# Transformer layer: two paged attentions, gated projection, routed 16-expert MoE

A Trainium2 kernel in Tile, and a series of changes to it. Each change is traced through the code, then its result is given.

The kernel projects 288 token rows through `w_in`, runs a stick-breaking and a softmax attention over prompt and paged caches, gates and projects the results, and routes the rows to 16 experts. `Driver` interleaves dense matmul generators with delayed streams, so the order in which instructions are traced is the order of the generator steps. The expert phase treats experts in 8 pairs: `fetch` gathers a pair's rows from `x2_d` by indices in `inv`, `turn` transposes them into `xeT`, `up` and `down` run the expert and add its output into `x2`. Rows beyond `CAP` are handled by the `tc.If(cnt > CAP)` branch with its own pool `ov`. Slots and semaphores come from the tile framework, which orders each access against the earlier traced accesses of the same tile that it conflicts with.

## The inputs

The reference program's inputs, by name, type and shape:

~~~text
x_prompt: float32 [1, 256, 1024]
x_sample: float32 [8, 4, 1024]
cache_sb_k: float32 [1, 20, 128, 8, 64]
cache_sb_v: float32 [1, 20, 128, 8, 64]
cache_moba_k: float32 [1, 20, 128, 8, 64]
cache_moba_v: float32 [1, 20, 128, 8, 64]
page_table: int32 [8, 2]
g_mix: float32 [1, 1024]
w_in: float32 [1, 1024, 5120]
w_proj_sb: float32 [1, 512, 1024]
w_proj_moba: float32 [1, 512, 1024]
w_out: float32 [1, 1024, 1024]
g_ffn: float32 [1, 1024]
w_router_group: float32 [1, 1024, 4]
b_router_group: float32 [1, 4]
w_router_expert: float32 [1, 1024, 16]
b_router_expert: float32 [1, 16]
w_expert_gate: float32 [1, 16, 1024, 256]
w_expert_up: float32 [1, 16, 1024, 256]
w_expert_down: float32 [1, 16, 256, 1024]
g_final: float32 [1024]
~~~

## The kernel

This version passes the check below. Parts that the changes do not touch are left out, as marked.

~~~python
from collections import deque
import numpy as np
import concourse.bass as bass
import concourse.tile as tile
from concourse import mybir
F32 = mybir.dt.float32
F32R = mybir.dt.float32r
BF16 = mybir.dt.bfloat16
I32 = mybir.dt.int32
AF = mybir.ActivationFunctionType
ALU = mybir.AluOpType
AX = mybir.AxisListType
PSUM = bass.MemoryType.PSUM
DRAM = bass.MemoryType.DRAM
D = 1024
NP_, NS = 256, 32
NT = NP_ + NS
NB, NQ = 8, 4
NH, HD = 8, 64
PAGE = 128
NPHYS = 20
NE, FE = 16, 256
CAP = 64
EPS = 1e-6
NEG = -1e30
TW = (128, 128, 32)
def const_blob():
    p = np.arange(128)
    cols = {}
    cols["ident"] = np.eye(128)
    cols["strict"] = np.where(p[None, :] < p[:, None], 0.0, NEG)
    cols["incl"] = np.where(p[None, :] <= p[:, None], 0.0, NEG)
    b, q = p // 32, p % 4
    c = np.arange(32)
    for g in range(2):
        same = (c[None, :] // 4) == (b[:, None] + 4 * g)
        cols[f"ns{g}"] = np.where(same & (c[None, :] % 4 < q[:, None]), 0.0, NEG)
        cols[f"ni{g}"] = np.where(same & (c[None, :] % 4 <= q[:, None]), 0.0, NEG)
    half = 8
    inv = np.float32(500000.0) ** (-np.arange(half, dtype=np.float32) / np.float32(half))
    for t in range(3):
        pos = (t * 128 + p if t < 2 else NP_ + p % 4).astype(np.float32)
        ang = (pos[:, None] * inv[None, :].astype(np.float32)).astype(np.float32)
        co, si = np.cos(ang), np.sin(ang)
        cols[f"rope{t}"] = np.concatenate([co, co, -si, si], axis=1)
    cols["mask8"] = (np.arange(8)[None, :] == (p[:, None] % 32) // 4)
    cols["sel"] = (np.arange(16)[None, :] == (b * 4 + q)[:, None])
    cols["tri"] = (p[:, None] < p[None, :])
    cols["tok"] = np.concatenate([np.stack([p, np.full(128, t), np.ones(128)], axis=1) for t in range(3)], axis=1)
    cols["pid2"] = p[:, None] % 64
    cols["io64"] = np.tile(1 + np.arange(64)[None, :], (128, 1))
    cols["g4"] = np.tile(np.arange(16)[None, :] // 4, (128, 1))
    cols["io16"] = np.tile(np.arange(16)[None, :], (128, 1))
    at, parts, off = {}, [], 0
    for k, v in cols.items():
        v = np.asarray(v, np.float32)
        at[k] = (off, off + v.shape[1])
        off += v.shape[1]
        parts.append(v)
    return np.ascontiguousarray(np.concatenate(parts, axis=1)), at
BLOB, AT = const_blob()
TC_ARGS = {"schedule_with_timeline_sim": True}
RINGS = (4, 2, 2)
class Driver:
    def __init__(self):
        self.now = 0.0
        self.dense = deque()
        self.streams = []
    def spawn(self, gen, delay=0.0):
        self.streams.append([self.now + delay, gen])
    def add(self, gen):
        self.dense.append(gen)
    def step_dense(self):
        while self.dense:
            try:
                self.now += next(self.dense[0])
                return True
            except StopIteration:
                self.dense.popleft()
        return False
    def run(self, drain_dense=True):
        while True:
            for st in self.streams:
                if st[0] <= self.now:
# ... lines 85 to 90 left out
                    break
            else:
                if not self.streams and not drain_dense:
                    return
# ... lines 95 to 99 left out
def build(tc, I, O):
    nc = tc.nc
    V = nc.vector
    mm = nc.tensor.matmul
    cst = tc.alloc_tile_pool(name="cst", bufs=1)
    wp = tc.alloc_tile_pool(name="wp", bufs=3)
    gx = tc.alloc_tile_pool(name="gx", bufs=1)
    gy = tc.alloc_tile_pool(name="gy", bufs=1)
    at = tc.alloc_tile_pool(name="at", bufs=1)
    ps = tc.alloc_tile_pool(name="ps", bufs=4, space=PSUM)
    dr = tc.alloc_tile_pool(name="dr", bufs=1, space=DRAM)
# ... lines 111 to 113 left out
    x2_d = dr.tile([NT, D + 4], F32, name="x2_d")
    NBUF = {"mm": 2, "at": 4, "ss": 1, "po": 1}
    def P(tag, name):
        return ps.tile([128, 512], F32, tag=tag, name=name, bufs=NBUF[tag])
    drv = Driver()
    xs = [at.tile([128, D], F32, tag="pg", name=f"xs{t}", bufs=5) for t in range(3)]
    blob = cst.tile([128, BLOB.shape[1]], F32, name="blob")
    gmix = cst.tile([128, 8], F32, name="gmix")
    ptb = cst.tile([128, 16], I32, name="ptb")
    nc.sync.dma_start(xs[0], I["x_prompt"][0:128, :])
    nc.scalar.dma_start(blob[:, 0:128], I["blob"][:, 0:128])
    nc.sync.dma_start(xs[1], I["x_prompt"][128:256, :])
    nc.scalar.dma_start(gmix, I["g_mix"].rearrange("(k p) -> p k", p=128))
    nc.sync.dma_start(xs[2][0:32], I["x_sample"])
    nc.scalar.dma_start(ptb, I["page_table"][None, :].broadcast_to([128, 16]))
    nc.scalar.dma_start(blob[:, 128:], I["blob"][:, 128:])
    def cc(name):
        a, b = AT[name]
        return blob[:, a:b]
    ident = cc("ident")
    bfc = cst.tile([128, 128 * 3 + 32 * 4], BF16, name="bfc")
# ... lines 135 to 138 left out
    rst1 = cst.tile([128, 128 + NT], F32, name="rst1")
    nc.gpsimd.memset(rst1, 1.0)
    nc.gpsimd.memset(rst1[:, 127:128], 0.0)
    rst, ones = rst1[:, 0:384], rst1[:, 128:128 + NT]
    epst = cst.tile([128, 1], F32, name="epst")
    V.memset(epst, EPS)
    st = cst.tile([128, 3, 4], F32, name="st")
    def rstd_of(ss, out, n):
        nc.scalar.activation(out, ss, AF.Ln, bias=epst[:n], scale=1.0 / D)
        nc.scalar.activation(out, out, AF.Exp, scale=-0.5)
    xT = gx.tile([128, 8, NT], F32, name="xT")
    xTh = gy.tile([128, 8, NT], F32R, tag="th", name="xTh")
    xTl = gy.tile([128, 8, NT], F32R, tag="tl", name="xTl")
    rb = cst.tile([128, NT], F32, name="rb")
    rb8 = cst.tile([128, NT], F32, name="rb8")
    xsrc = [xs[0], xs[1], xs[2][0:32]]
    raw_x = []
    for i in range(6):
        kk, t = divmod(i, 3)
        n = TW[t]
        cols = slice(t * 128, t * 128 + n)
        ks = slice(4 * kk, 4 * kk + 4)
        pt = P(("at", "at", "at", "at", "ss", "po")[i], f"xt{t}_{kk}")
        pv = pt[:, 0:4 * n].rearrange("p (k t) -> p k t", k=4)
        for k in range(4):
            nc.tensor.transpose(pv[:, k, :], xsrc[t][:, (4 * kk + k) * 128:(4 * kk + k + 1) * 128], ident[:n, :n])
        xg = at.tile([128, 4, 128], F32, tag="KT", name=f"xg{t}_{kk}", bufs=4)
        V.tensor_mul(xg[:, :, 0:n], pv, gmix[:, ks, None].broadcast_to([128, 4, n]))
        nc.scalar.copy(xTh[:, ks, cols], xg[:, :, 0:n])
        eng = nc.gpsimd if t == 0 else V
        eng.tensor_sub(xTl[:, ks, cols], xg[:, :, 0:n], xTh[:, ks, cols].bitcast(F32))
        raw_x.append((ks, cols, pv))
    pidx = cst.tile([128, NB], I32, name="pidx")
    for g in range(2):
        hs = slice(64 * g, 64 * g + 64)
        i = nc.gpsimd.tensor_scalar(pidx[hs], ptb[hs, g::2], float(PAGE // 2), cc("pid2")[hs], op0=ALU.mult, op1=ALU.add)
        tc.keep_in_program_order(i)
    tc.keep_in_program_order(nc.gpsimd.tensor_copy(bfc, blob[:, AT["ident"][0]:AT["ni1"][1]]))
    junk = at.tile([128, D], F32, tag="pg", name="junk", bufs=5)
    for t in range(3):
        n = TW[t]
        nc.scalar.activation(junk[:n], xsrc[t], AF.Square, accum_out=st[:n, t, 0:1])
        rstd_of(st[:n, t, 0:1], st[:n, t, 1:2], n)
    def bcast_rstd():
        pt = P("at", "rb")
        for t in range(3):
            n = TW[t]
            dg = at.tile([128, 128], F32, tag="t1", name=f"dg{t}", bufs=2)
            V.tensor_scalar_mul(dg[:n, 0:n], ident[:n, 0:n], st[:n, t, 1:2])
            mm(pt[:, t * 128:t * 128 + n], ones[:n, 0:128], dg[:n, 0:n], start=True, stop=True)
        nc.scalar.copy(rb, pt[:, 0:NT])
        V.tensor_scalar_mul(rb8, rb, 0.125)
    raws, ring_after = {}, {}
    def raw(key, src, shape=(8, 256)):
        if key not in raws:
            t = wp.tile([128, *shape], F32, tag="raw", name=f"raw{key}")
            if key == "i2":
                for hf in range(2):
                    nc.sync.dma_start(t[:, :, hf * 128:(hf + 1) * 128], src[:, :, hf * 128:(hf + 1) * 128])
            else:
                load = nc.sync.dma_start(t, src)
                if key in ring_after:
                    with tc.issue_after(load.ins):
                        ring_loads(ring_after[key])
            raws[key] = t
        return raws[key]
    def split(src, name, shape=(8, 128)):
        h = wp.tile([128, *shape], F32R, tag="wh", name=f"h{name}")
        nc.scalar.copy(h, src)
        l = wp.tile([128, *shape], F32R, tag="wl", name=f"l{name}")
        V.tensor_sub(l, src, h.bitcast(F32))
        return h, l
    def held(h, l, mh, ml, o):
        n = len(mh)
        for k in range(n):
            mm(o, h[:, k, :], mh[k], start=(k == 0), stop=False)
            mm(o, h[:, k, :], ml[k], start=False, stop=False)
            mm(o, l[:, k, :], mh[k], start=False, stop=(k == n - 1))
            yield 370.0
    def ks_of(t, n):
        return [t[:, k, :] for k in range(n)]
    w_in = I["w_in"].rearrange("(k p) c -> p k c", p=128)
    def g1(ct, fin):
        c = ct // 2
        r = raw(f"i{c}", w_in[:, :, c * 256:(c + 1) * 256])
        h, l = split(r[:, :, (ct % 2) * 128:(ct % 2) * 128 + 128], f"i{ct}")
        pt = P("mm", f"g{ct}")
        yield from held(h, l, ks_of(xTh, 8), ks_of(xTl, 8), pt[:, 0:NT])
        fin(pt[:, 0:NT])
    oT = [gy.tile([128, 4, NT], F32, name=f"oT{x}") for x in range(2)]
    gates = {}
    pad = []
    for i in range(3):
        t = at.tile([128, 384], F32, name=f"pad{i}")
        nc.gpsimd.memset(t[:, NT:384], 0.0)
        pad.append(t)
    npad = [0]
    S = [dict(), dict()]
    for x in range(2):
        S[x]["kT"] = at.tile([128, 4, NT], F32, tag="kT", name=f"kT{x}", bufs=2)
        S[x]["qT"] = at.tile([128, 4, NT], F32, tag="qT", name=f"qT{x}", bufs=2)
        S[x]["vn"] = at.tile([128, 3, 512], F32, tag="vn", name=f"vn{x}", bufs=2)
        S[x]["left"] = 12
    names = [("p_sbk", "p_sbv", "s_sbk", "s_sbv"), ("p_mk", "p_mv", "s_mk", "s_mv")]
    def store(dp, ds, j, nt):
        js = slice(j * 128, (j + 1) * 128)
        nc.sync.dma_start(O[dp].rearrange("(t p) c -> p t c", p=128)[:, :, js], nt[:, 0:2, :])
        nc.sync.dma_start(O[ds][:, js], nt[0:32, 2, :])
    def done(x):
        S[x]["left"] -= 1
        if S[x]["left"] == 0:
            drv.spawn(prompt_attn(x))
            start_sample(x)
    def start_sample(x):
        if S[x]["left"] or (x == 1 and "through" not in S[0]):
            return
        Qb = at.tile([128, 4, NB, NH, NQ], F32, tag="Qb", name=f"Qb{x}")
        nc.gpsimd.memset(Qb, 0.0)
        for j in range(4):
            for s in range(2):
                nc.gpsimd.tensor_copy(Qb[64 * s:64 * s + 64, j, :, 2 * j + s, :],
                                      S[x]["qT"][64 * s:64 * s + 64, j, 256:NT].rearrange("p (b q) -> p b q", q=NQ))
        S[x]["Qb"] = Qb
        drv.spawn(sample_attn(x), 2000)
    def to_nat(src, name):
        pt = P("at", f"nt{name}")
        pv = pt[:, 0:384].rearrange("p (t c) -> p t c", t=3)
        for t in range(3):
            nc.tensor.transpose(pv[:, t, :], src[:, t * 128:(t + 1) * 128], ident)
        return pv
    def k_plain(x, j):
        kT = S[x]["kT"]
        pt = P("at", f"ntk{x}{j}")
        pv = pt[:, 0:384].rearrange("p (t c) -> p t c", t=3)
        for t in range(3):
            nc.tensor.transpose(pv[:TW[t], t, :], kT[:, j, t * 128:t * 128 + TW[t]], ident)
        nt = at.tile([128, 3, 128], F32, tag="nat", name=f"nk{x}{j}", bufs=4)
        nc.any.tensor_copy(nt[:, 0:2, :], pv[:, 0:2, :])
        nc.any.tensor_copy(nt[0:32, 2, :], pv[0:32, 2, :])
        store(names[x][0], names[x][2], j, nt)
        done(x)
        yield 270.0, 0.0
    def v_plain(x, j, src):
        pv = to_nat(src, f"v{x}{j}")
        vn = S[x]["vn"][:, :, j * 128:(j + 1) * 128]
        nc.any.tensor_copy(vn, pv)
        store(names[x][1], names[x][3], j, vn)
        done(x)
        yield 330.0, 0.0
# ... lines 288 to 290 left out
    def roped(x, j, src, isq):
        pv = to_nat(src, f"r{isq}{j}")
        nt = at.tile([128, 3, 128], F32, tag="nat", name=f"nr{isq}{j}", bufs=4)
        nc.any.tensor_copy(nt, pv)
        v = nt.rearrange("p t (h d) -> p t h d", d=HD)
        a = at.tile([128, 3, 2, 16], F32, tag="ra", name=f"ra{isq}{j}", bufs=2)
        b = at.tile([128, 3, 2, 16], F32, tag="rb", name=f"rb{isq}{j}", bufs=2)
        G = nc.vector
# ... lines 299 to 315 left out
    def next_pad():
        npad[0] += 1
        return pad[npad[0] % 3]
    def fin_k0(j):
        def fin(o):
            V.tensor_mul(S[0]["kT"][:, j, :], o, rb)
            drv.spawn(k_plain(0, j), 1000)
        return fin
    def fin_q0(j):
        def fin(o):
            V.tensor_mul(S[0]["qT"][:, j, :], o, rb8)
            done(0)
        return fin
    def fin_v(x, j):
        def fin(o):
            t = next_pad()
            V.tensor_mul(t[:, 0:NT], o, rb)
            drv.spawn(v_plain(x, j, t), 1000)
        return fin
    def fin_r(x, j, isq):
        def fin(o):
            t = next_pad()
            V.tensor_mul(t[:, 0:NT], o, rb)
            drv.spawn(roped(x, j, t, isq), 1000)
        return fin
    def fin_g(i):
        def fin(o):
            g = gx.tile([128, NT], F32, tag="g", name=f"gate{i}", bufs=18)
            V.tensor_mul(g, o, rb)
            gates[i] = g
        return fin
    def soft_sb(sc, w, resets, name):
        t = at.tile([128, 384], F32, tag="t1", name=f"t1{name}", bufs=2)
        nc.scalar.activation(t[:, :w], sc, AF.Abs)
        nc.scalar.activation(t[:, :w], t[:, :w], AF.Exp, scale=-1.0)
        nc.scalar.activation(t[:, :w], t[:, :w], AF.Ln, bias=1.0)
        s = at.tile([128, 384], F32, tag="t2", name=f"t2{name}", bufs=3)
        V.scalar_tensor_tensor(s[:, :w], sc, 0.0, t[:, :w], op0=ALU.max, op1=ALU.add)
        V.tensor_tensor_scan(out=t[:, :w][:, ::-1], data0=resets[:, ::-1], data1=s[:, :w][:, ::-1],
                             initial=0.0, op0=ALU.mult, op1=ALU.add)
        V.tensor_sub(s[:, :w], sc, t[:, :w])
        nc.scalar.activation(s[:, :w], s[:, :w], AF.Exp)
        return s
    last_exp = {}
    def soft_mx(sc, segs, name):
        s = at.tile([128, 384], F32, tag="t2", name=f"p{name}", bufs=3)
        m = at.tile([128, 4], F32, tag="m", name=f"m{name}", bufs=4)
        for i, (a, b) in enumerate(segs):
            V.tensor_reduce(m[:, i:i + 1], sc[:, a:b], axis=AX.X, op=ALU.max, negate=True)
            last_exp[name[0] == "s"] = nc.scalar.activation(s[:, a:b], sc[:, a:b], AF.Exp, bias=m[:, i:i + 1],
                                                            accum_out=m[:, 2 + i:3 + i])
        ns = len(segs)
        V.reciprocal(m[:, 2:2 + ns], m[:, 2:2 + ns])
        for i, (a, b) in enumerate(segs):
            V.tensor_scalar_mul(s[:, a:b], s[:, a:b], m[:, 2 + i:3 + i])
        return s
    def prompt_attn(x):
# ... lines 373 to 376 left out
        def score(h):
            j, lo = h // 2, 64 * (h % 2)
            q, k = qT[lo:lo + 64, j, :], kT[lo:lo + 64, j, :]
            pt = P("at", f"sc{x}{h}")
            mm(pt[:, 0:128], q[:, 0:128], k[:, 0:128], start=True, stop=False)
            mm(pt[:, 0:128], identb, msk, start=False, stop=True)
            mm(pt[:, 128:384], q[:, 128:256], k[:, 0:256], start=True, stop=False)
            mm(pt[:, 256:384], identb, msk, start=False, stop=True)
            if x == 0:
                wgt[h] = soft_sb(pt[:, 0:384], 384, rst, f"{x}{h}")
            else:
                wgt[h] = soft_mx(pt, [(0, 128), (128, 384)], f"{x}{h}")
        t0 = {}
        for i in range(9):
# ... lines 391 to 404 left out
            aT = at.tile([128, 384], F32, tag="t3", name=f"aT{x}{h}", bufs=2)
# ... lines 406 to 414 left out
    def pages(src, b, name):
        t = at.tile([128, 1024], F32, tag="pg", name=name, bufs=5)
        nc.gpsimd.indirect_dma_start(out=t, out_offset=None, in_=src,
                                     in_offset=bass.IndirectOffsetOnAxis(ap=pidx[:, b:b + 1], axis=0),
                                     bounds_check=NPHYS * PAGE // 2 - 1, oob_is_err=False)
        return t.rearrange("p (c d) -> p c d", c=2)
    def sample_attn(x):
        ck, cv = (I["cache_sb_k"], I["cache_sb_v"]) if x == 0 else (I["cache_moba_k"], I["cache_moba_v"])
        kT, vn, Qb = S[x]["kT"], S[x]["vn"], S[x]["Qb"]
        for G in range(2):
# ... lines 425 to 430 left out
            KT = []
            for bb in range(4):
                b = 4 * G + bb
                kp = pages(ck, b, f"kp{x}{b}")
                kt = at.tile([128, 4, 256], F32, tag="KT", name=f"KT{x}{b}", bufs=4)
                for c in range(2):
                    pk = P("at", f"pk{x}{b}{c}")
                    pv = pk.rearrange("p (j t) -> p j t", j=4)
                    for j in range(4):
                        nc.tensor.transpose(pv[:, j, :], kp[:, c, j * 128:(j + 1) * 128], ident)
                    nc.any.tensor_copy(kt[:, :, c::2], pv)
                    yield 440.0, 700.0
                KT.append(kt)
            for j in range(4):
                for bb in range(4):
# ... lines 446 to 448 left out
            if x == 0:
                a = soft_sb(pt[:, 0:NT], NT, ones, f"s{x}{G}")
                yield 0.0, 4500.0
            else:
                a = soft_mx(pt, [(0, NT)], f"s{x}{G}")
                yield 0.0, 3000.0
# ... lines 455 to 458 left out
            aT = at.tile([128, 384], F32, tag="t3", name=f"aTs{x}{G}", bufs=2)
            nc.any.tensor_copy(aT[:, 0:256], pa[:, 0:256])
            nc.any.tensor_copy(aT[0:32, 256:384], pa[0:32, 256:384])
            yield 330.0, 1200.0
            po = P("at", f"pos{x}{G}")
            mm(po, aT[0:32, 256:384], vn[0:32, 2, :], start=True, stop=False)
            vps = [pages(cv, 4 * G + bb, f"vp{x}{G}{bb}") for bb in range(4)]
            for c in range(2):
# ... lines 467 to 469 left out
            om = at.tile([128, 512], F32, tag="om", name=f"om{x}{G}")
            V.tensor_mul(om.rearrange("p (h d) -> p h d", d=HD), po.rearrange("p (h d) -> p h d", d=HD),
                         cc("mask8")[:, :, None].broadcast_to([128, 8, HD]))
            yield 2700.0, 1200.0
            pd = P("at", f"pd{x}{G}")
            for j in range(4):
                mm(pd[:, j * 16:(j + 1) * 16], om[:, j * 128:(j + 1) * 128], cc("sel"), start=True, stop=True)
            nc.any.tensor_copy(oT[x][:, :, 256 + 16 * G:272 + 16 * G],
                               pd[:, 0:64].rearrange("p (j t) -> p j t", j=4))
            yield 430.0, 0.0
        if x == 0:
            S[0]["through"] = True
            start_sample(1)
    drv.add(g1(4, fin_k0(0)))
    for _ in range(8):
        drv.step_dense()
    bcast_rstd()
    for ks, cols, pv in raw_x:
        nc.any.tensor_copy(xT[:, ks, cols], pv)
    for j in range(1, 4):
        drv.add(g1(4 + j, fin_k0(j)))
    for j in range(4):
        drv.add(g1(8 + j, fin_v(0, j)))
    for j in range(4):
        drv.add(g1(j, fin_q0(j)))
# ... lines 495 to 504 left out
    gz = tc.alloc_tile_pool(name="gz", bufs=1)
    xm = tc.alloc_tile_pool(name="xm", bufs=1, side="right")
    x2 = xm.tile([128, 3, D + 4], F32, name="x2")
    V.memset(x2[:, :, D:], 0.0)
    sq = xm.tile([128, 3, 3], F32, name="sq")
    V.memset(sq, 1.0)
    junk2 = xm.tile([128, 512], F32, name="junk2")
    with tc.issue_after(last_exp[0].ins), tc.issue_after(last_exp[1].ins):
        for i in range(16):
            nc.scalar.activation(gates[i], gates[i], AF.Sigmoid)
        tc.keep_in_program_order(nc.scalar.preload_act_table_set("natural_log_exp_and_others"))
    oTh = [gz.tile([128, 4, NT], F32R, name="oTh0"), gy.tile([128, 4, NT], F32R, tag="th", name="oTh1")]
    oTl = [gz.tile([128, 4, NT], F32R, name="oTl0"), gy.tile([128, 4, NT], F32R, tag="tl", name="oTl1")]
    for x in range(2):
        nc.scalar.copy(oTh[x], oT[x])
        V.tensor_sub(oTl[x], oT[x], oTh[x].bitcast(F32))
    wpr = [I["w_proj_sb"].rearrange("(j p) c -> p j c", p=128), I["w_proj_moba"].rearrange("(j p) c -> p j c", p=128)]
    mh, ml = {}, {}
    def proj(x, c4):
        r = raw(f"p{x}{c4 // 2}", wpr[x][:, :, c4 // 2 * 512:c4 // 2 * 512 + 512], (4, 512))
        h, l = split(r[:, :, c4 % 2 * 256:c4 % 2 * 256 + 256], f"p{x}{c4}", (4, 256))
        for i in range(2):
            ct = 2 * c4 + i
            pt = P("mm", f"p{x}{ct}")
            cs = slice(i * 128, i * 128 + 128)
            yield from held(h[:, :, cs], l[:, :, cs], ks_of(oTh[x], 4), ks_of(oTl[x], 4), pt[:, 0:NT])
            if x == 0:
                V.tensor_mul(gates[ct], pt[:, 0:NT], gates[ct])
                continue
            V.tensor_mul(gates[8 + ct], pt[:, 0:NT], gates[8 + ct])
            V.tensor_add(gates[ct], gates[ct], gates[8 + ct])
            mh[ct] = gx.tile([128, NT], F32R, tag="g", name=f"mh{ct}", bufs=18)
            nc.scalar.copy(mh[ct], gates[ct])
            ml[ct] = gx.tile([128, NT], F32R, tag="g", name=f"ml{ct}", bufs=18)
            V.tensor_sub(ml[ct], gates[ct], mh[ct].bitcast(F32))
    wr = xm.tile([128, 8, 24], F32, name="wr")
# ... lines 541 to 543 left out
    gffn = xm.tile([128, 8], F32, name="gffn")
    nc.sync.dma_start(gffn, I["g_ffn"].rearrange("(k p) -> p k", p=128))
    V.tensor_mul(wr, wr, gffn[:, :, None].broadcast_to([128, 8, 24]))
    br = xm.tile([128, 24], F32, name="br")
# ... lines 548 to 550 left out
    gpk = xm.tile([128, 8], F32, name="gpk")
# ... lines 552 to 554 left out
    trib = xm.tile([128, 128], BF16, name="trib")
    nc.gpsimd.tensor_copy(trib, cc("tri"))
    onesb = xm.tile([128, 128], BF16, name="onesb")
    nc.gpsimd.memset(onesb, 1.0)
    tokb = xm.tile([128, 3, 3], BF16, name="tokb")
    nc.gpsimd.tensor_copy(tokb, cc("tok").rearrange("p (t c) -> p t c", c=3))
    def outp(dt):
        c = dt // 2
        r = raw(f"o{c}", w_out[:, :, c * 256:(c + 1) * 256])
        h, l = split(r[:, :, (dt % 2) * 128:(dt % 2) * 128 + 128], f"o{dt}")
        pt = P("mm", f"o{dt}")
        o = pt[:, 0:NT]
        yield from held(h, l, mh, ml, o)
        xt = xm.tile([128, NT], F32, tag="xt", name=f"xt{dt}", bufs=3)
        V.tensor_add(xt, o, xT[:, dt, :])
        drv.spawn(back(dt, xt), 900)
    SQ = {3: (0, 512), 6: (512, 896), 7: (896, 1024)}
    def rows_out(cs):
        nc.sync.dma_start(x2_d[0:NP_, cs].rearrange("(t p) c -> p t c", p=128), x2[:, 0:2, cs])
        nc.sync.dma_start(x2_d[NP_:NT, cs], x2[0:32, 2, cs])
# ... lines 575 to 593 left out
    rings = [tc.alloc_tile_pool(name="ring0", bufs=RINGS[0], side="right")]
    W = [[None, None, None] for _ in range(8)]
    def slot_tile(i, shape, name):
        i %= sum(RINGS)
        r = 0
        while i >= RINGS[r]:
            i -= RINGS[r]
            r += 1
        return rings[r].tile(shape, F32, tag="w", name=name)
    def ring_load():
        for i in range(24):
            pr, part = divmod(i, 3)
            if part < 2:
                e = 2 * pr + part
                t = slot_tile(i, [128, 8, 512], f"gu{e}")
                srcs = [(t[:, :, 0:256], I["w_expert_gate"][e].rearrange("(p k) f -> p k f", k=8)),
                        (t[:, :, 256:512], I["w_expert_up"][e].rearrange("(p k) f -> p k f", k=8))]
            else:
                t = slot_tile(i, [128, 2, 2, D], f"wd{pr}")
                srcs = [(t[:, u], I["w_expert_down"][2 * pr + u].rearrange("(p k) d -> p k d", k=2)) for u in range(2)]
            W[pr][part] = t
            for dst, src in srcs:
                yield dst, src
    loads = ring_load()
    def ring_loads(n, eng=nc.sync):
        for _ in range(n):
            dst, src = next(loads)
            eng.dma_start(dst, src)
    ring_after.update({"p00": 2, "p01": 2, "p10": 2, "p11": 2, "o0": 1, "o1": 1, "o2": 1, "o3": 1})
    for x in range(2):
# ... lines 624 to 628 left out
    rings.append(tc.alloc_tile_pool(name="ring1", bufs=RINGS[1], side="right"))
# ... lines 630 to 634 left out
    wk = tc.alloc_tile_pool(name="wk", bufs=1)
    rings.append(tc.alloc_tile_pool(name="ring2", bufs=RINGS[2], side="right"))
    rp = tc.alloc_tile_pool(name="rp", bufs=1)
    ioi = rp.tile([128, 384], I32, name="ioi")
    nc.gpsimd.iota(ioi, pattern=[[1, 384]], base=0, channel_multiplier=0)
    io384 = wk.tile([128, 384], F32, name="io384")
    nc.gpsimd.tensor_copy(io384, ioi)
    xes = [wk.tile([128, D + 4], F32, name=f"xe{i}") for i in range(2)]
    for i in range(2):
        nc.gpsimd.memset(xes[i], 0.0)
    ssum = rp.tile([128, 3], F32, name="ssum")
    V.tensor_reduce(ssum, sq, axis=AX.X, op=ALU.add)
    rstd_of(ssum, x2[:, :, D], 128)
    rows_out(slice(512, D + 4))
    lg = rp.tile([128, 3, 24], F32, name="lg")
    V.memset(lg, 0.0)
    posm = rp.tile([128, 3, 16], F32, name="posm")
    V.memset(posm, 0.0)
    for t in range(3):
        n = TW[t]
        V.scalar_tensor_tensor(lg[:n, t, :], lgp[:n, t * 24:(t + 1) * 24], x2[:n, t, D:D + 1], br[:n],
                               op0=ALU.mult, op1=ALU.add)
    def s3(name, *dims, dt=F32):
        return rp.tile([128, 3, *dims], dt, name=name)
# ... lines 659 to 672 left out
    OH = [s3("OH0", 16), s3("OH1", 16)]
# ... lines 674 to 679 left out
    for t in range(3):
        n = TW[t]
        o = pt[:n, t * 16:(t + 1) * 16]
        for u in range(t):
            mm(o, onesb[:TW[u], :n], OHs[:TW[u], u, :], start=(u == 0), stop=False)
        mm(o, trib[:n, :n], OHs[:n, t, :], start=(t == 0), stop=True)
    o = pt[:, 48:64]
    for t in range(3):
        mm(o, onesb[:TW[t], :], OHs[:TW[t], t, :], start=(t == 0), stop=(t == 2))
    for t in range(3):
        n = TW[t]
        V.scalar_tensor_tensor(posm[:n, t, :], pt[:n, t * 16:(t + 1) * 16], 1.0, OHs[:n, t, :], op0=ALU.add, op1=ALU.mult)
    def fetch(pr):
        nfet[0] = nc.gpsimd.indirect_dma_start(out=xes[pr % 2], out_offset=None, in_=x2_d[:, :],
                                            in_offset=bass.IndirectOffsetOnAxis(ap=inv[:, pr:pr + 1], axis=0),
                                            bounds_check=NT - 1, oob_is_err=False)
    nfet = [None]
    BIG = 65536.0
    onehot = [rp.tile([128, 16, CAP], BF16, name=f"oneh{t}") for t in range(3)]
    inv = wk.tile([128, 8], I32, name="inv")
    invf = wk.tile([128, 8], F32, name="invf")
    i1 = rp.tile([128, 8], F32, name="i1")
    pi = P("at", "inv")
    piv = pi[:, 0:24].rearrange("p (r c) -> p r c", c=3)
    for (e0, e1) in ((0, 4), (4, 16)):
        for t in range(3):
            n = TW[t]
            i = V.tensor_tensor(onehot[t][:n, e0:e1, :], posm[:n, t, e0:e1, None].broadcast_to([n, e1 - e0, CAP]),
                            cc("io64")[:n, None, :].broadcast_to([n, e1 - e0, CAP]), op=ALU.is_equal)
            if e0:
                tc.keep_in_program_order(i)
        for pr in range(e0 // 2, e1 // 2):
            for t in range(3):
                n = TW[t]
                mm(piv[:, pr, :], onehot[t][:n, 2 * pr:2 * pr + 2, :].rearrange("p e s -> p (e s)"), tokb[:n, t, :],
                   start=(t == 0), stop=(t == 2))
        rs = slice(e0 // 2, e1 // 2)
        V.tensor_scalar(i1[:, rs], piv[:, rs, 1], 128.0, BIG, op0=ALU.mult, op1=ALU.add)
        V.scalar_tensor_tensor(i1[:, rs], piv[:, rs, 2], -BIG, i1[:, rs], op0=ALU.mult, op1=ALU.add)
        V.tensor_add(inv[:, rs], piv[:, rs, 0], i1[:, rs])
        V.tensor_add(invf[:, rs], piv[:, rs, 0], i1[:, rs])
        if e0 == 0:
            fetch(0)
            fetch(1)
            with tc.issue_after(nfet[0].ins):
                gfb = wk.tile([128, D], F32, name="gfb")
                nc.gpsimd.dma_start(gfb, I["g_final"][None, :].broadcast_to([128, D]))
                ring_loads(2 * RINGS[2], nc.gpsimd)
    def bc(ap, *dims):
        return ap.broadcast_to([128, 3, *dims])
    ge, gs, ee, es, w2 = s3("ge", 4), s3("gs"), s3("ee", 2), s3("es"), s3("w2", 2)
# ... lines 731 to 759 left out
    for pr in range(8):
        for t in range(3):
            n = TW[t]
            mm(pwv[:, pr, :], onehot[t][:n, 2 * pr:2 * pr + 2, :].rearrange("p e s -> p (e s)"),
               cw3[:n, t, 2 * pr:2 * pr + 2, :].rearrange("p e c -> p (e c)"), start=(t == 0), stop=(t == 2))
    wsl = wk.tile([128, 8], F32, name="wsl")
    for i in range(2):
        V.tensor_reduce(wsl[64 * i:64 * i + 64, :], pwv[64 * i:64 * i + 64, :, 3 * i:3 * i + 3], axis=AX.X, op=ALU.add)
    mxc = rp.tile([128, 1], F32, name="mxc")
    V.tensor_reduce(mxc, pt[:, 48:64], axis=AX.X, op=ALU.max)
    mxi = rp.tile([128, 1], I32, name="mxi")
# ... lines 771 to 774 left out
    cw_d = dr.tile([128, 3, NE], F32, name="cw_d")
    cnt = nc.values_load(mxi[0:1, 0:1], min_val=0, max_val=NT)
    with tc.If(cnt > CAP):
        ov = tc.alloc_tile_pool(name="ov", bufs=1)
        nc.sync.dma_start(cw_d, cw)
        xnT = ov.tile([128, 8, NT], F32, name="xnT")
        for t in range(3):
            n = TW[t]
            xo = ov.tile([128, D], F32, name=f"xo{t}", tag="xo")
            V.tensor_scalar_mul(xo[:n], x2[:n, t, 0:D], x2[:n, t, D:D + 1])
            xv = xo[:n].rearrange("t (p k) -> t k p", k=8)
            for k in range(8):
                pt = P("at", f"ox{t}{k}")
                nc.tensor.transpose(pt[:, 0:n], xv[:, k, :], ident[:n, :n])
                V.tensor_scalar_mul(xnT[:, k, t * 128:t * 128 + n], pt[:, 0:n], gpk[:, k:k + 1])
        with tc.For_i(0, NE, 1) as e:
            cwe = ov.tile([128, 3], F32, name="cwe")
            nc.sync.dma_start(cwe, cw_d[:, :, bass.ds(e, 1)].rearrange("p t o -> p (t o)"))
            for fk in range(2):
                fs = slice(fk * 128, (fk + 1) * 128)
                wgt = ov.tile([128, 8, 128], F32, name=f"owg{fk}", tag="owg")
                nc.sync.dma_start(wgt, I["w_expert_gate"][bass.ds(e, 1)].rearrange("o (p k) f -> p (o k) f", k=8)[:, :, fs])
                wut = ov.tile([128, 8, 128], F32, name=f"owu{fk}", tag="owu")
                nc.sync.dma_start(wut, I["w_expert_up"][bass.ds(e, 1)].rearrange("o (p k) f -> p (o k) f", k=8)[:, :, fs])
                wdt = ov.tile([128, D], F32, name=f"owd{fk}", tag="owd")
                nc.sync.dma_start(wdt, I["w_expert_down"][bass.ds(e, 1)].rearrange("o f d -> (o f) d")[fs, :])
                for t in range(3):
                    n = TW[t]
                    pg, pu = P("mm", f"opg{fk}{t}"), P("mm", f"opu{fk}{t}")
                    for k in range(8):
                        xx = xnT[:, k, t * 128:t * 128 + n]
                        mm(pg[:n, 0:128], xx, wgt[:, k, :], start=(k == 0), stop=(k == 7))
                        mm(pu[:n, 0:128], xx, wut[:, k, :], start=(k == 0), stop=(k == 7))
                    hh = ov.tile([128, 128], F32, name=f"ohh{fk}{t}", tag="ohh")
                    nc.scalar.activation(hh[:n], pg[:n, 0:128], AF.Silu)
                    V.scalar_tensor_tensor(hh[:n], hh[:n], cwe[:n, t:t + 1], pu[:n, 0:128], op0=ALU.mult, op1=ALU.mult)
                    ph = P("at", f"oph{fk}{t}")
                    nc.tensor.transpose(ph[:, 0:n], hh[:n], ident[:n, :n])
                    hT = ov.tile([128, 128], F32, name=f"ohT{fk}{t}", tag="ohT")
                    V.tensor_copy(hT[:, 0:n], ph[:, 0:n])
                    for c in range(2):
                        pd = P("mm", f"opd{fk}{t}{c}")
                        mm(pd[:n], hT[:, 0:n], wdt[:, c * 512:(c + 1) * 512], start=True, stop=True)
                        V.tensor_add(x2[:n, t, c * 512:(c + 1) * 512], x2[:n, t, c * 512:(c + 1) * 512], pd[:n])
        ov.release()
    rp.release()
    mo = tc.alloc_tile_pool(name="mo", bufs=1)
    ring_loads(48 - 2 * sum(RINGS))
    xeTs, rsl = {}, {}
    def turn(pr):
        xeT = mo.tile([128, 8, 128], F32, tag="xeT", name=f"xeT{pr}", bufs=2)
        xv = xes[pr % 2][:, 0:D].rearrange("t (p k) -> t k p", k=8)
        rsl[pr] = mo.tile([128, 1], F32, tag="rsl", name=f"rsl{pr}", bufs=3)
        V.tensor_copy(rsl[pr], xes[pr % 2][:, D:D + 1])
        for kk in range(2):
            pt = P("at", f"xe{pr}{kk}")
            pv = pt.rearrange("p (k t) -> p k t", k=4)
            for k in range(4):
                nc.tensor.transpose(pv[:, k, :], xv[:, 4 * kk + k, :], ident)
            ks = slice(4 * kk, 4 * kk + 4)
            V.tensor_mul(xeT[:, ks, :], pv, gpk[:, ks, None].broadcast_to([128, 4, 128]))
        xeTs[pr] = xeT
    def up(pr):
        gu = W[pr]
        pt = P("mm", f"gu{pr}")
        for k in range(8):
            for i in range(2):
                mm(pt[64 * i:64 * i + 64, :], xeTs[pr][:, k, 64 * i:64 * i + 64], gu[i][:, k, :],
                   start=(k == 0), stop=(k == 7))
            if k == 3 and pr < 7:
                if pr < 6:
                    fetch(pr + 2)
                turn(pr + 1)
            yield 920.0
        h = mo.tile([128, 256], F32, tag="h", name=f"h{pr}", bufs=2)
        nc.scalar.activation(h, pt[:, 0:256], AF.Silu, scale=rsl[pr])
        V.scalar_tensor_tensor(h, pt[:, 256:512], rsl[pr], h, op0=ALU.mult, op1=ALU.mult)
        drv.spawn(down(pr, h), 1500)
    def down(pr, h):
# ... lines 854 to 858 left out
        hT = mo.tile([128, 2, 128], F32, tag="hT", name=f"hT{pr}", bufs=2)
        nc.any.tensor_copy(hT, ph[:, 0:256].rearrange("p (k t) -> p k t", k=2))
        PT = mo.tile([128, 384], F32R, tag="PT", name=f"PT{pr}", bufs=2)
        V.tensor_scalar(PT, io384, invf[:, pr:pr + 1], None, op0=ALU.is_equal)
        yield 220.0, 700.0
        ys = []
        for c in range(2):
            pd = P("at", f"pd{pr}{c}")
            for k in range(2):
                for i in range(2):
                    mm(pd[64 * i:64 * i + 64, :], hT[:, k, 64 * i:64 * i + 64], wd[:, i, k, c * 512:(c + 1) * 512],
                       start=(k == 0), stop=(k == 1))
            yh = mo.tile([128, 512], F32R, tag="yh", name=f"yh{pr}{c}", bufs=4)
            nc.scalar.activation(yh, pd, AF.Copy, scale=wsl[:, pr:pr + 1])
            yl = mo.tile([128, 512], F32R, tag="yl", name=f"yl{pr}{c}", bufs=4)
            V.scalar_tensor_tensor(yl, pd, wsl[:, pr:pr + 1], yh.bitcast(F32), op0=ALU.mult, op1=ALU.subtract)
            ys.append((yh, yl))
            yield 1850.0, 0.0
        yield 0.0, 1200.0
        for t in range(3):
            n = TW[t]
            for c in range(2):
                pq = P("at", f"pq{pr}{t}{c}")
                mm(pq, PT[:, t * 128:(t + 1) * 128], ys[c][0], start=True, stop=False)
                mm(pq, PT[:, t * 128:(t + 1) * 128], ys[c][1], start=False, stop=True)
                cs = slice(c * 512, (c + 1) * 512)
                V.tensor_add(x2[:n, t, cs], x2[:n, t, cs], pq[:n])
                yield 430.0, 300.0
    turn(0)
# ... lines 888 to 891 left out
    for t in range(3):
        n = TW[t]
        junk = mo.tile([128, D], F32, tag="xeT", name=f"fj{t}", bufs=2)
# ... lines 895 to 908 left out
_IN_SHAPES = {
# ... lines 910 to 917 left out
_OUT_SHAPES = [
# ... lines 919 to 924 left out
def kernel(**inputs):
# ... lines 926 to 932 left out
    for name, a in arrays.items():
        I[name[3:]] = nc.dram_tensor(name, a.shape, mybir.dt.from_np(a.dtype), kind="ExternalInput").ap()
    for name, shape, _ in _OUT_SHAPES:
        O[name] = nc.dram_tensor(f"out_{name}", shape, F32, kind="ExternalOutput").ap()
# ... lines 937 to 941 left out
~~~

## The check

Each version is built for the chip and then run in the instruction-level simulator with its race detector on. The run must end, and the outputs must be finite and agree with the reference within bounds. A version can fail by a data race (a PSUM bank conflict among them), a semaphore race, a deadlock, NaN or inf, wrong values, a read of memory that it has not written, or a refusal by the build. The simulator fills memory that was never written with NaN and refuses most reads of bytes that still belong to an earlier tile. Tile gives a tile its slot at its first write; tiles of one tag take their slots in the order in which the code first writes them, while other ready work may be reordered; a deadlock over slots is found when the kernel is built.

## Change 1, to the kernel above

~~~diff
--- before.py
+++ after.py
@@ -1,4 +1,5 @@
 from collections import deque
+from contextlib import nullcontext
 import numpy as np
 import concourse.bass as bass
 import concourse.tile as tile
@@ -61,6 +62,7 @@
 BLOB, AT = const_blob()
 TC_ARGS = {"schedule_with_timeline_sim": True}
 RINGS = (4, 2, 2)
+NXE = 3
 class Driver:
     def __init__(self):
         self.now = 0.0
@@ -152,7 +154,7 @@
     rb = cst.tile([128, NT], F32, name="rb")
     rb8 = cst.tile([128, NT], F32, name="rb8")
     xsrc = [xs[0], xs[1], xs[2][0:32]]
-    raw_x = []
+    raw_x, lastx = [], [None, None]
     for i in range(6):
         kk, t = divmod(i, 3)
         n = TW[t]
@@ -164,9 +166,9 @@
             nc.tensor.transpose(pv[:, k, :], xsrc[t][:, (4 * kk + k) * 128:(4 * kk + k + 1) * 128], ident[:n, :n])
         xg = at.tile([128, 4, 128], F32, tag="KT", name=f"xg{t}_{kk}", bufs=4)
         V.tensor_mul(xg[:, :, 0:n], pv, gmix[:, ks, None].broadcast_to([128, 4, n]))
-        nc.scalar.copy(xTh[:, ks, cols], xg[:, :, 0:n])
+        lastx[0] = nc.scalar.copy(xTh[:, ks, cols], xg[:, :, 0:n])
         eng = nc.gpsimd if t == 0 else V
-        eng.tensor_sub(xTl[:, ks, cols], xg[:, :, 0:n], xTh[:, ks, cols].bitcast(F32))
+        lastx[1] = eng.tensor_sub(xTl[:, ks, cols], xg[:, :, 0:n], xTh[:, ks, cols].bitcast(F32))
         raw_x.append((ks, cols, pv))
     pidx = cst.tile([128, NB], I32, name="pidx")
     for g in range(2):
@@ -221,7 +223,9 @@
     def g1(ct, fin):
         c = ct // 2
         r = raw(f"i{c}", w_in[:, :, c * 256:(c + 1) * 256])
-        h, l = split(r[:, :, (ct % 2) * 128:(ct % 2) * 128 + 128], f"i{ct}")
+        with tc.issue_after(lastx[0].ins) if ct == 5 else nullcontext():
+            with tc.issue_after(lastx[1].ins) if ct == 5 else nullcontext():
+                h, l = split(r[:, :, (ct % 2) * 128:(ct % 2) * 128 + 128], f"i{ct}")
         pt = P("mm", f"g{ct}")
         yield from held(h, l, ks_of(xTh, 8), ks_of(xTl, 8), pt[:, 0:NT])
         fin(pt[:, 0:NT])
@@ -484,8 +488,9 @@
     for _ in range(8):
         drv.step_dense()
     bcast_rstd()
-    for ks, cols, pv in raw_x:
-        nc.any.tensor_copy(xT[:, ks, cols], pv)
+    with tc.issue_after(lastx[1].ins):
+        for ks, cols, pv in raw_x:
+            V.tensor_copy(xT[:, ks, cols], pv)
     for j in range(1, 4):
         drv.add(g1(4 + j, fin_k0(j)))
     for j in range(4):
@@ -639,8 +644,8 @@
     nc.gpsimd.iota(ioi, pattern=[[1, 384]], base=0, channel_multiplier=0)
     io384 = wk.tile([128, 384], F32, name="io384")
     nc.gpsimd.tensor_copy(io384, ioi)
-    xes = [wk.tile([128, D + 4], F32, name=f"xe{i}") for i in range(2)]
-    for i in range(2):
+    xes = [wk.tile([128, D + 4], F32, name=f"xe{i}") for i in range(NXE)]
+    for i in range(NXE):
         nc.gpsimd.memset(xes[i], 0.0)
     ssum = rp.tile([128, 3], F32, name="ssum")
     V.tensor_reduce(ssum, sq, axis=AX.X, op=ALU.add)
@@ -690,7 +695,7 @@
         n = TW[t]
         V.scalar_tensor_tensor(posm[:n, t, :], pt[:n, t * 16:(t + 1) * 16], 1.0, OHs[:n, t, :], op0=ALU.add, op1=ALU.mult)
     def fetch(pr):
-        nfet[0] = nc.gpsimd.indirect_dma_start(out=xes[pr % 2], out_offset=None, in_=x2_d[:, :],
+        nfet[0] = nc.gpsimd.indirect_dma_start(out=xes[pr % NXE], out_offset=None, in_=x2_d[:, :],
                                             in_offset=bass.IndirectOffsetOnAxis(ap=inv[:, pr:pr + 1], axis=0),
                                             bounds_check=NT - 1, oob_is_err=False)
     nfet = [None]
@@ -721,6 +726,8 @@
         if e0 == 0:
             fetch(0)
             fetch(1)
+        else:
+            fetch(2)
             with tc.issue_after(nfet[0].ins):
                 gfb = wk.tile([128, D], F32, name="gfb")
                 nc.gpsimd.dma_start(gfb, I["g_final"][None, :].broadcast_to([128, D]))
@@ -780,7 +787,7 @@
         xnT = ov.tile([128, 8, NT], F32, name="xnT")
         for t in range(3):
             n = TW[t]
-            xo = ov.tile([128, D], F32, name=f"xo{t}", tag="xo")
+            xo = ov.tile([128, D], F32, name=f"xo{t}", tag="owg")
             V.tensor_scalar_mul(xo[:n], x2[:n, t, 0:D], x2[:n, t, D:D + 1])
             xv = xo[:n].rearrange("t (p k) -> t k p", k=8)
             for k in range(8):
@@ -823,9 +830,9 @@
     xeTs, rsl = {}, {}
     def turn(pr):
         xeT = mo.tile([128, 8, 128], F32, tag="xeT", name=f"xeT{pr}", bufs=2)
-        xv = xes[pr % 2][:, 0:D].rearrange("t (p k) -> t k p", k=8)
+        xv = xes[pr % NXE][:, 0:D].rearrange("t (p k) -> t k p", k=8)
         rsl[pr] = mo.tile([128, 1], F32, tag="rsl", name=f"rsl{pr}", bufs=3)
-        V.tensor_copy(rsl[pr], xes[pr % 2][:, D:D + 1])
+        V.tensor_copy(rsl[pr], xes[pr % NXE][:, D:D + 1])
         for kk in range(2):
             pt = P("at", f"xe{pr}{kk}")
             pv = pt.rearrange("p (k t) -> p k t", k=4)
@@ -837,13 +844,13 @@
     def up(pr):
         gu = W[pr]
         pt = P("mm", f"gu{pr}")
+        if pr + NXE < 8:
+            fetch(pr + NXE)
         for k in range(8):
             for i in range(2):
                 mm(pt[64 * i:64 * i + 64, :], xeTs[pr][:, k, 64 * i:64 * i + 64], gu[i][:, k, :],
                    start=(k == 0), stop=(k == 7))
             if k == 3 and pr < 7:
-                if pr < 6:
-                    fetch(pr + 2)
                 turn(pr + 1)
             yield 920.0
         h = mo.tile([128, 256], F32, tag="h", name=f"h{pr}", bufs=2)
~~~

The change adds a third `xes` buffer, issues `fetch(2)` and the `gfb` and ring loads in the second expert group, puts `xo` under tag `owg`, and orders early splits and copies behind `lastx`. Two things are to be checked: whether each `fetch` follows the write of its `inv` column and the `turn` reads of its buffer, and whether the `lastx` edges leave every slot wait satisfiable.

The two loop passes write `inv[:, rs]` for columns 0-1, then 2-7. `fetch(0)` and `fetch(1)` follow the first write, `fetch(2)` the second, and `up(0)` to `up(4)` issue fetches 3 to 7 later still. `fetch(pr + NXE)` refills `xes[pr % NXE]`, last read by `turn(pr)`. Its generator step also reads `xeTs[pr]`, which only `turn(pr)` sets, so that read is traced first and the gather waits for it. `turn(3)` runs in `up(2)`, after `fetch(3)` in `up(0)`. Both orders hold.

`lastx` ends with the scalar copy and the vector subtract of `i` = 5. They need `xg` slots (tag `KT`, 4), freed by the copies and subtracts of `i` = 0 and 1. The six PSUM tiles take 4 `at`, 1 `ss` and 1 `po` slots, so none waits for a `raw_x` copy. `hi5` and `li5` find free slots among three.

The fifth `at` tile, `rb`, waits for a `raw_x` copy; that copy needs only `pv` and `lastx[1]`. `dg2` waits on `rb`'s matmul, but no copy needs `dg2`. No circle exists. `xo` and `wgt` share the one `owg` slot, and each new tile there waits for the readers of the one before.

Verdict: it passes the check.

Result: the version passed the check.

## Change 2, to the kernel above

~~~diff
--- before.py
+++ after.py
@@ -721,6 +721,8 @@
         if e0 == 0:
             fetch(0)
             fetch(1)
+        else:
+            fetch(2)
             with tc.issue_after(nfet[0].ins):
                 gfb = wk.tile([128, D], F32, name="gfb")
                 nc.gpsimd.dma_start(gfb, I["g_final"][None, :].broadcast_to([128, D]))
@@ -780,7 +782,7 @@
         xnT = ov.tile([128, 8, NT], F32, name="xnT")
         for t in range(3):
             n = TW[t]
-            xo = ov.tile([128, D], F32, name=f"xo{t}", tag="xo")
+            xo = ov.tile([128, D], F32, name=f"xo{t}", tag="owg")
             V.tensor_scalar_mul(xo[:n], x2[:n, t, 0:D], x2[:n, t, D:D + 1])
             xv = xo[:n].rearrange("t (p k) -> t k p", k=8)
             for k in range(8):
~~~

The change issues `fetch(2)` with the second expert group, moves the `gfb` and ring loads behind it, and gives `xo` the tag `owg`. Two things are to be checked: whether `xes[0]` still holds the rows of pair 0 when `turn(0)` reads it, and whether the `owg` slot is free of `xo` readers before `wgt` is written.

There are two buffers, and `fetch` writes `xes[pr % 2]`. The first loop pass issues `fetch(0)` into `xes[0]` and `fetch(1)` into `xes[1]`. The second pass issues `fetch(2)`, and 2 % 2 = 0, so it also writes `xes[0]`. `turn(0)` is called only after the loop, after `rp.release()`. No printed line reads `xes[0]` between the two gathers, and both write it, so Tile orders the later one after the earlier as a second write of the same buffer, and it replaces the earlier one's rows wherever pair 2's index is in bounds.

`turn(0)` therefore transposes pair 2's rows into `xeT0` and copies pair 2's `D:D + 1` column into `rsl[0]`. `up(0)` multiplies them by `W[0]`, while `wsl[:, 0:1]` and `invf[:, 0:1]` still describe pair 0. The second `fetch(2)`, at `k == 3` of `up(0)`, comes after `turn(0)` and serves only `turn(2)`.

The `owg` slot is in order: `xo` and `wgt` are each 4096 bytes per partition, and the `wgt` load waits for the last `xo` transposes. Experts 0 and 1 work on other experts' rows, and their results are added to `x2` at pair 0's tokens.

Verdict: it gives wrong values.

Result: the version gave wrong values.

~~~text
output 0 (1, 256, 1024): relative error 1.111e-01 (under 2e-2 is asked for); farthest at (0, 248, 744): 9.18466854095459 for -2.793116569519043
output 1 (8, 4, 1024): relative error 6.557e-02 (under 2e-2 is asked for); farthest at (0, 0, 171): -0.5124061703681946 for -5.6260552406311035
output 2 (1, 1, 256, 8, 64): relative error 6.291e-07 (under 2e-2 is asked for); farthest at (0, 0, 127, 4, 36): -2.5949177742004395 for -2.594911575317383
output 3 (1, 1, 256, 8, 64): relative error 6.319e-07 (under 2e-2 is asked for); farthest at (0, 0, 48, 3, 7): 1.9556411504745483 for 1.9556351900100708
output 4 (1, 1, 256, 8, 64): relative error 6.330e-07 (under 2e-2 is asked for); farthest at (0, 0, 19, 3, 11): 2.311309337615967 for 2.3113155364990234
[cut]
~~~

## Change 3, on top of change 1

~~~diff
--- before.py
+++ after.py
@@ -803,8 +803,7 @@
                 nc.sync.dma_start(wgt, I["w_expert_gate"][bass.ds(e, 1)].rearrange("o (p k) f -> p (o k) f", k=8)[:, :, fs])
                 wut = ov.tile([128, 8, 128], F32, name=f"owu{fk}", tag="owu")
                 nc.sync.dma_start(wut, I["w_expert_up"][bass.ds(e, 1)].rearrange("o (p k) f -> p (o k) f", k=8)[:, :, fs])
-                wdt = ov.tile([128, D], F32, name=f"owd{fk}", tag="owd")
-                nc.sync.dma_start(wdt, I["w_expert_down"][bass.ds(e, 1)].rearrange("o f d -> (o f) d")[fs, :])
+                hTs = []
                 for t in range(3):
                     n = TW[t]
                     pg, pu = P("mm", f"opg{fk}{t}"), P("mm", f"opu{fk}{t}")
@@ -817,12 +816,18 @@
                     V.scalar_tensor_tensor(hh[:n], hh[:n], cwe[:n, t:t + 1], pu[:n, 0:128], op0=ALU.mult, op1=ALU.mult)
                     ph = P("at", f"oph{fk}{t}")
                     nc.tensor.transpose(ph[:, 0:n], hh[:n], ident[:n, :n])
-                    hT = ov.tile([128, 128], F32, name=f"ohT{fk}{t}", tag="ohT")
+                    hT = ov.tile([128, 128], F32, name=f"ohT{fk}{t}", tag=f"ohT{t}")
                     V.tensor_copy(hT[:, 0:n], ph[:, 0:n])
-                    for c in range(2):
+                    hTs.append(hT)
+                for c in range(2):
+                    cs = slice(c * 512, (c + 1) * 512)
+                    wdt = ov.tile([128, 512], F32, name=f"owd{fk}{c}", tag="owd")
+                    nc.sync.dma_start(wdt, I["w_expert_down"][bass.ds(e, 1)].rearrange("o f d -> (o f) d")[fs, cs])
+                    for t in range(3):
+                        n = TW[t]
                         pd = P("mm", f"opd{fk}{t}{c}")
-                        mm(pd[:n], hT[:, 0:n], wdt[:, c * 512:(c + 1) * 512], start=True, stop=True)
-                        V.tensor_add(x2[:n, t, c * 512:(c + 1) * 512], x2[:n, t, c * 512:(c + 1) * 512], pd[:n])
+                        mm(pd[:n], hTs[t][:, 0:n], wdt, start=True, stop=True)
+                        V.tensor_add(x2[:n, t, cs], x2[:n, t, cs], pd[:n])
         ov.release()
     rp.release()
     mo = tc.alloc_tile_pool(name="mo", bufs=1)
~~~

The change splits the overflow path's `wdt` into two column halves, loaded one after the other, and keeps the three `hT` tiles for use after the gate and up loop. Two things are to be checked: whether each `hTs[t]` keeps its slot and values through both halves, and whether the second `wdt` half is written only after the matmuls on the first have read theirs.

`hT` now has the tags `ohT0`, `ohT1` and `ohT2`, one slot each, so the three tiles of one `fk` live side by side. `V.tensor_copy(hT[:, 0:n], ph[:, 0:n])` fills exactly the columns that `hTs[t][:, 0:n]` later reads. Within one expert the next write to a tag is the `fk` = 1 copy, traced after both `c` halves of `fk` = 0, so it waits for the `c` = 1 matmul on the old tile; between experts the back edge of `tc.For_i` is a full barrier. Values and slots hold through both halves.

`wdt` has one slot under `owd` and four tiles per expert, from two `fk` times two `c`. Each tile is loaded, then read by three matmuls. The next load needs that slot and waits for their release; those matmuls need only `hTs`, the loaded half and an `mm` slot. The two `mm` slots are freed by the SiLU and the vector multiply for `pg` and `pu`, and by the add for each `pd`, none of which needs a later `wdt`.

The source `[fs, cs]` supplies the 512 columns that the add to `x2[:n, t, cs]` names, once per `t`, `c` and `fk`. The sums are unchanged.

Verdict: it passes the check.

Result: the version passed the check.

## Change 4, to the kernel above

~~~diff
--- before.py
+++ after.py
@@ -842,8 +842,6 @@
                 mm(pt[64 * i:64 * i + 64, :], xeTs[pr][:, k, 64 * i:64 * i + 64], gu[i][:, k, :],
                    start=(k == 0), stop=(k == 7))
             if k == 3 and pr < 7:
-                if pr < 6:
-                    fetch(pr + 2)
                 turn(pr + 1)
             yield 920.0
         h = mo.tile([128, 256], F32, tag="h", name=f"h{pr}", bufs=2)
~~~

The change removes from `up` the call `fetch(pr + 2)` and its guard, leaving `turn(pr + 1)` at `k == 3`. Two things are to be checked: whether `xes[pr % 2]` holds the rows of pair `pr` at every `turn(pr)`, and whether the `D:D + 1` column copied into `rsl[pr]` belongs to the same pair as `wsl` and `invf`.

The printed calls that remain are `fetch(0)` and `fetch(1)` in the first expert-group pass. They fill `xes[0]` with pair 0 and `xes[1]` with pair 1. `turn(0)` and `turn(1)` read the right rows. The removed call was made for `pr` = 0 to 5 and supplied pairs 2 to 7. Without it `turn(2)`, `turn(4)` and `turn(6)` read `xes[0]`, still pair 0, and `turn(3)`, `turn(5)` and `turn(7)` read `xes[1]`, still pair 1. The memory has been written, so every read is legal and finite, but six of the eight turns take rows of another pair.

The column `xes[pr % 2][:, D:D + 1]` comes from the same stale rows, so `rsl[2]` to `rsl[7]` hold the scales of pair 0 or 1. `wsl[:, pr:pr + 1]` and `invf[:, pr:pr + 1]` are indexed by `pr` itself and belong to the current pair.

Experts 4 to 15 are thus applied to the tokens of experts 0 to 3, weighted for other tokens, and `PT` adds the products into `x2` at those other tokens' rows.

Verdict: it gives wrong values.

Result: the version gave wrong values.

~~~text
output 0 (1, 256, 1024): relative error 2.568e-01 (under 2e-2 is asked for); farthest at (0, 72, 301): 8.796981811523438 for -4.0321173667907715
output 1 (8, 4, 1024): relative error 2.352e-01 (under 2e-2 is asked for); farthest at (6, 2, 458): -8.16077709197998 for -0.024948222562670708
output 2 (1, 1, 256, 8, 64): relative error 6.291e-07 (under 2e-2 is asked for); farthest at (0, 0, 127, 4, 36): -2.5949177742004395 for -2.594911575317383
output 3 (1, 1, 256, 8, 64): relative error 6.319e-07 (under 2e-2 is asked for); farthest at (0, 0, 48, 3, 7): 1.9556411504745483 for 1.9556351900100708
output 4 (1, 1, 256, 8, 64): relative error 6.330e-07 (under 2e-2 is asked for); farthest at (0, 0, 19, 3, 11): 2.311309337615967 for 2.3113155364990234
[cut]
~~~

## Change 5, on top of change 3

~~~diff
--- before.py
+++ after.py
@@ -724,10 +724,8 @@
         V.tensor_add(inv[:, rs], piv[:, rs, 0], i1[:, rs])
         V.tensor_add(invf[:, rs], piv[:, rs, 0], i1[:, rs])
         if e0 == 0:
-            fetch(0)
-            fetch(1)
-        else:
-            fetch(2)
+            for pr in range(NXE):
+                fetch(pr)
             with tc.issue_after(nfet[0].ins):
                 gfb = wk.tile([128, D], F32, name="gfb")
                 nc.gpsimd.dma_start(gfb, I["g_final"][None, :].broadcast_to([128, D]))
~~~

The change issues all `NXE` initial fetches, with the `gfb` and ring loads behind them, in the first pass of the expert-group loop. Two things are to be checked: whether every `inv` column that these `fetch` calls read has been written by that pass, and whether the inner loop's use of the name `pr` leaves later uses of `pr` with the intended value.

In the pass with `(e0, e1)` = (0, 4), `rs` is `slice(0, 2)`. `V.tensor_add(inv[:, rs], ...)` then writes columns 0 and 1, the first write to `inv`. `NXE` is 3, so the new loop calls `fetch(0)`, `fetch(1)` and `fetch(2)` right after it. `fetch(2)` passes `inv[:, 2:3]` as its offsets. Column 2 is written only by the next pass, where `rs` is `slice(2, 8)`, and that write is traced after the gather. The tracker can only make the write wait for the read, so `fetch(2)` reads bytes of `inv` that this tile has not written.

The name `pr` is harmless. The matmul loop over `pr` has ended before the new loop, which leaves it at 2. The next pass and the later `for pr in range(8)` rebind it, and `fetch`, `turn`, `up` and `down` take it as a parameter.

The read of `inv` column 2 breaks the check. No printed line repeats that gather, since `up(0)` fetches pair 3.

Verdict: it reads memory that it has not written, or goes out of bounds.

Result: the version read memory that it had not written, or went out of bounds.

~~~text
RuntimeError: Attempt to read data for sbuf tensor inv_3449 (id: 406) accessed memory that's potentially conflicting with
  - rawo2_3178 (line 196, 
~~~

## Change 6, to the kernel above

~~~diff
--- before.py
+++ after.py
@@ -61,6 +61,7 @@
 BLOB, AT = const_blob()
 TC_ARGS = {"schedule_with_timeline_sim": True}
 RINGS = (4, 2, 2)
+NXE = 3
 class Driver:
     def __init__(self):
         self.now = 0.0
@@ -639,8 +640,8 @@
     nc.gpsimd.iota(ioi, pattern=[[1, 384]], base=0, channel_multiplier=0)
     io384 = wk.tile([128, 384], F32, name="io384")
     nc.gpsimd.tensor_copy(io384, ioi)
-    xes = [wk.tile([128, D + 4], F32, name=f"xe{i}") for i in range(2)]
-    for i in range(2):
+    xes = [wk.tile([128, D + 4], F32, name=f"xe{i}") for i in range(NXE)]
+    for i in range(NXE):
         nc.gpsimd.memset(xes[i], 0.0)
     ssum = rp.tile([128, 3], F32, name="ssum")
     V.tensor_reduce(ssum, sq, axis=AX.X, op=ALU.add)
@@ -690,7 +691,7 @@
         n = TW[t]
         V.scalar_tensor_tensor(posm[:n, t, :], pt[:n, t * 16:(t + 1) * 16], 1.0, OHs[:n, t, :], op0=ALU.add, op1=ALU.mult)
     def fetch(pr):
-        nfet[0] = nc.gpsimd.indirect_dma_start(out=xes[pr % 2], out_offset=None, in_=x2_d[:, :],
+        nfet[0] = nc.gpsimd.indirect_dma_start(out=xes[pr % NXE], out_offset=None, in_=x2_d[:, :],
                                             in_offset=bass.IndirectOffsetOnAxis(ap=inv[:, pr:pr + 1], axis=0),
                                             bounds_check=NT - 1, oob_is_err=False)
     nfet = [None]
@@ -719,8 +720,8 @@
         V.tensor_add(inv[:, rs], piv[:, rs, 0], i1[:, rs])
         V.tensor_add(invf[:, rs], piv[:, rs, 0], i1[:, rs])
         if e0 == 0:
-            fetch(0)
-            fetch(1)
+            for pr in range(NXE):
+                fetch(pr)
             with tc.issue_after(nfet[0].ins):
                 gfb = wk.tile([128, D], F32, name="gfb")
                 nc.gpsimd.dma_start(gfb, I["g_final"][None, :].broadcast_to([128, D]))
@@ -780,7 +781,7 @@
         xnT = ov.tile([128, 8, NT], F32, name="xnT")
         for t in range(3):
             n = TW[t]
-            xo = ov.tile([128, D], F32, name=f"xo{t}", tag="xo")
+            xo = ov.tile([128, D], F32, name=f"xo{t}", tag="owg")
             V.tensor_scalar_mul(xo[:n], x2[:n, t, 0:D], x2[:n, t, D:D + 1])
             xv = xo[:n].rearrange("t (p k) -> t k p", k=8)
             for k in range(8):
@@ -823,9 +824,9 @@
     xeTs, rsl = {}, {}
     def turn(pr):
         xeT = mo.tile([128, 8, 128], F32, tag="xeT", name=f"xeT{pr}", bufs=2)
-        xv = xes[pr % 2][:, 0:D].rearrange("t (p k) -> t k p", k=8)
+        xv = xes[pr % NXE][:, 0:D].rearrange("t (p k) -> t k p", k=8)
         rsl[pr] = mo.tile([128, 1], F32, tag="rsl", name=f"rsl{pr}", bufs=3)
-        V.tensor_copy(rsl[pr], xes[pr % 2][:, D:D + 1])
+        V.tensor_copy(rsl[pr], xes[pr % NXE][:, D:D + 1])
         for kk in range(2):
             pt = P("at", f"xe{pr}{kk}")
             pv = pt.rearrange("p (k t) -> p k t", k=4)
@@ -837,13 +838,13 @@
     def up(pr):
         gu = W[pr]
         pt = P("mm", f"gu{pr}")
+        if pr + NXE < 8:
+            fetch(pr + NXE)
         for k in range(8):
             for i in range(2):
                 mm(pt[64 * i:64 * i + 64, :], xeTs[pr][:, k, 64 * i:64 * i + 64], gu[i][:, k, :],
                    start=(k == 0), stop=(k == 7))
             if k == 3 and pr < 7:
-                if pr < 6:
-                    fetch(pr + 2)
                 turn(pr + 1)
             yield 920.0
         h = mo.tile([128, 256], F32, tag="h", name=f"h{pr}", bufs=2)
~~~

The change adds a third `xes` buffer, issues three fetches in the first expert-group pass, moves later fetches to the start of `up`, and gives `xo` the tag `owg`. Two things are to be checked: whether `inv[:, pr:pr + 1]` is written before each initial `fetch(pr)` reads it, and whether `fetch(pr + NXE)` overwrites its buffer only after `turn(pr)` has read it.

`inv` is filled in two pieces. The pass with `e0` = 0 and `e1` = 4 has `rs` equal to `slice(0, 2)` and writes columns 0 and 1; the pass (4, 16) writes columns 2 to 7. `for pr in range(NXE)` stands under `if e0 == 0` and runs `pr` = 0, 1, 2. The first two gathers read written columns. `fetch(2)` reads `inv[:, 2:3]`, whose only write is traced one pass later. No earlier write exists for it to wait on, so the gather reads a part of `inv` that has not been written.

The refill is in order. `up(pr)` calls `fetch(pr + NXE)` for `pr` up to 4, into `xes[pr % NXE]`. The same generator step reads `xeTs[pr]`, which only `turn(pr)` sets, so the reads of that buffer are traced before the gather that overwrites it.

The fault lies in the first pass, at the offset read of `fetch(2)`. No later printed line gathers pair 2 again, because the fetches in `up` begin at pair 3.

Verdict: it reads memory that it has not written, or goes out of bounds.

Result: the version read memory that it had not written, or went out of bounds.

~~~text
RuntimeError: Attempt to read data for sbuf tensor inv_3449 (id: 406) accessed memory that's potentially conflicting with
  - rawo2_3178 (line 195, 
~~~
